# A change to a kernel

A Trainium2 kernel in raw Bass. Each change is traced through the code before it is run; then its result is given, and at the end why.

## The inputs

From the reference program:

~~~python
D_MODEL = 2048
BATCH = 1
SEQ = 256
DEPTH = 2
DEC_BATCH = 1
DEC_SEQ = 32
PAST_LEN = 256
CHUNK = 64
N_MIXERS = 2
N_LRU_LAYERS = (DEPTH + 1) // 2
N_POOL_LAYERS = DEPTH // 2
D_RNN = D_MODEL
LRU_HEADS = 8
LRU_BLOCK = D_RNN // LRU_HEADS
CONV_WIDTH = 4
LRU_C = 8.0
POOL_WINDOWS = (2, 4, 8, 16)
POOL_GROUPS = 4
POOL_GROUP_DIM = D_MODEL // POOL_GROUPS
POOL_STATE = max(POOL_WINDOWS) - 1
MOE_GROUPS = 4
MOE_EXPERTS_PER_GROUP = 4
N_EXPERTS = MOE_GROUPS * MOE_EXPERTS_PER_GROUP
MOE_TOP_K = 2
D_EXPERT = 512
DEEPNORM_ALPHA = (2.0 * DEPTH) ** 0.25
DEEPNORM_BETA = (8.0 * DEPTH) ** -0.25
LN_EPS = 1e-5
kernel_name = "hawk_pool_hmoe_stream_step"
F32 = jnp.float32
~~~

The reference program's inputs, by name, type and shape:

~~~text
x_prompt: float32 [1, 256, 2048]
x_sample: float32 [1, 32, 2048]
state_lru_h: float32 [1, 1, 2048]
state_lru_conv: float32 [1, 1, 3, 2048]
state_pool: float32 [1, 1, 15, 2048]
lru_w_in: float32 [1, 2048, 4096]
lru_conv_w: float32 [1, 4, 2048]
lru_conv_b: float32 [1, 2048]
lru_w_a: float32 [1, 8, 256, 256]
lru_b_a: float32 [1, 8, 256]
lru_w_x: float32 [1, 8, 256, 256]
lru_b_x: float32 [1, 8, 256]
lru_lambda: float32 [1, 2048]
lru_w_out: float32 [1, 2048, 2048]
pool_w: float32 [1, 4, 512, 512]
pool_scale: float32 [1, 2048]
ln_g: float32 [2, 2, 2048]
ln_b: float32 [2, 2, 2048]
moe_router_g_w: float32 [2, 2048, 4]
moe_router_g_b: float32 [2, 4]
moe_router_e_w: float32 [2, 2048, 16]
moe_router_e_b: float32 [2, 16]
moe_w_gate_up: float32 [2, 16, 2048, 1024]
moe_w_down: float32 [2, 16, 512, 2048]
~~~

## The kernel

This version passes the check below. Parts that the changes do not touch are left out, as marked.

~~~python
import numpy as np
import concourse.bass as bass
# ... lines 3 to 8 stand in the diff
AX = mybir.AxisListType
D = 2048
KD = D // 128
TP, TS = 256, 32
T = TP + TS
TILES = [(0, 128), (128, 128), (256, 32)]
HEADS = 8
CW = 4
TG = TP + TS + CW - 1
SEAM = TP + CW - 2
UX = TG + CW - 1
NG, NE = 4, 4
FE = 512
KF = FE // 128
# ... lines 23 to 28 stand in the diff
SLOT0 = 4
C_OUT = 3 * HEADS
# ... lines 31 to 41 stand in the diff
def dmas_of(n):
    return 2 if n < C_OUT and n % 3 == 2 else 1
def ready_at(n):
# ... lines 45 to 50 stand in the diff
    def start(self, i, per):
        self.i, self.per, self.n = i, per, 0
    def __call__(self, ins):
        self.n += 1
        ins.then_inc(self.sem, 1)
# ... lines 56 to 58 left out
def encoder_step(nc, A, O):
    ctx = ExitStack()
    with ctx:
        def sb(name, shape, dt=F32):
            return ctx.enter_context(nc.sbuf_tensor(name, shape, dt))
        def sem(name):
# ... lines 65 to 73 stand in the diff
        ident = sb("ident", [128, 128])
        ones = sb("ones", [128, 128])
        onesd = sb("onesd", [128, 128])
        before = sb("before", [128, 128])
        iota_i = sb("iota_i", [128, 128], I32)
# ... lines 79 to 85 stand in the diff
        half_bx = sb("half_bx", [128, KD])
# ... lines 87 to 100 left out
        gate4 = sb("gate4", [128, 3, 4])
# ... lines 102 to 110 left out
        slotno = sb("slotno", [128, 3, 1])
        route_f = sb("route_f", [128, 8])
        route_i = sb("route_i", [1, 2, 8], I32)
        ps = ctx.enter_context(nc.psum_tensor("ps", [128, 8, 512], F32))
        def carve(tensor, at, *shape):
            n = int(np.prod(shape))
            v = tensor[:, at:at + n]
# ... lines 118 to 148 stand in the diff
        lam_exp = sem("lam_exp")
        vself = sem("vself")
        tr_full = [sem(f"tr_full{i}") for i in range(4)]
# ... lines 152 to 164 left out
        var_ready = [sem(f"var_ready{i}") for i in range(4)]
# ... lines 166 to 172 stand in the diff
        ex_out = [sem(f"ex_out{i}") for i in two]
# ... lines 174 to 187 stand in the diff
        cst_done, cstT_full, cstT_ready = sem("cst_done"), sem("cstT_full"), sem("cstT_ready")
        pst_full, pst_copied = sem("pst_full"), sem("pst_copied")
        pext_ready, pool_diff = sem("pext_ready"), sem("pool_diff")
        out_st, out_y = sem("out_st"), sem("out_y")
# ... lines 192 to 198 left out
        def ring_at(n):
            return ring[:, slot_of(n), :]
        block = ctx.enter_context(nc.Block())
        @block.sync
        def _(eng):
# ... lines 204 to 207 left out
            def lru_head(h, hh, it):
                for j in range(3):
# ... lines 210 to 219 left out
                    else:
                        if it is not None:
                            need = eng.snap(it * 6 + (n - NSLOT + 1))
                            eng.wait_ge(chunks_done, need)
                        for a, w in enumerate((w_a, w_x)):
                            src = w[bass.ds(h * (256 * 256), 256 * 256)]\
                                .rearrange("(k p j) -> p k j", k=2, p=128)
                            eng.dma_start(dst[:, a * 512:(a + 1) * 512].rearrange("p (k j) -> p k j", k=2), src)\
                               .then_inc(ring_ready[slot_of(n)], 16)
# ... lines 229 to 234 left out
            for i in range(N_OUT):
                n = C_OUT + i
# ... lines 237 to 250 stand in the diff
                        n += 1
            extra = 0
            for l, base in enumerate((C_MOE0, C_MOE1)):
# ... lines 254 to 264 stand in the diff
                with eng.If(n_win > NG):
                    with eng.Fori(NG, n_win) as w:
# ... lines 267 to 270 left out
                if l == 0:
                    extra = eng.snap(n_win - NG)
# ... lines 273 to 279 left out
        def _(eng):
            eng.memset(ident[:, :], 0.0).then_inc(consts, 1)
            eng.memset(before[:, :], 1.0).then_inc(consts, 1)
            eng.memset(ones[:, :], 1.0).then_inc(consts, 1)
            eng.memset(onesd[:, :], 1.0 / D).then_inc(consts, 1)
            eng.wait_ge(consts, 4)
            eng.affine_select(out=ident[:, :], in_=ident[:, :], compare_op=ALU.not_equal, fill=1.0, base=0,
                              pattern=[[-1, 128]], channel_multiplier=1).then_inc(consts, 1)
# ... lines 288 to 299 stand in the diff
            rows(V_CW, A["lru_conv_w"].rearrange("l w (b p) -> (l w b) p", p=128))
            rows(V_CB, A["lru_conv_b"].rearrange("l (b p) -> (l b) p", p=128))
# ... lines 302 to 304 left out
            rows(V_LNG, A["ln_g"].rearrange("l j (b p) -> (l j b) p", p=128))
            rows(V_LNB, A["ln_b"].rearrange("l j (b p) -> (l j b) p", p=128))
# ... lines 307 to 320 stand in the diff
                        continue
                    i, q = n // 4, n % 4
                    t0, m = TILES[i]
                    eng.wait_ge(tr_full[which], n + 1)
# ... lines 325 to 327 left out
                    else:
# ... lines 329 to 344 stand in the diff
            eng.activation(mark[0:1, 31:32], tiny[0:1, 0:1], ACT.Copy).then_inc(ri_read, 1)
            with eng.Fori(0, HEADS // 2) as it:
                for hh in range(2):
                    h = it * 2 + hh
                    eng.wait_ge(chunks_done, it * 6 + (3 * hh + 1))
# ... lines 350 to 354 left out
                    eng.wait_ge(chunks_done, it * 6 + (3 * hh + 2))
                    eng.wait_ge(head_done, it * 2 + (hh + 1))
                    eng.activation(GS[:, :, 0:T], ps[:, 2:4, 0:T], ACT.Square).then_inc(gsq_ready, 1)
# ... lines 358 to 395 left out
            def moe(l):
# ... lines 397 to 402 left out
                if l == 0:
                    eng.wait_ge(cstT_full, 1)
                    eng.activation(cstT[:, :], ps[:, 2, 0:128], ACT.Copy).then_inc(cstT_ready, 1)
# ... lines 406 to 408 left out
                    for j, o in enumerate(dst):
                        eng.dma_start(o.rearrange("(b p) -> b p", p=128), cstT[j:128:8, :]).then_inc(out_st, 16)
# ... lines 411 to 432 stand in the diff
                if l == 0:
                    act_extra.append(eng.snap(n_win - NG))
            act_extra = []
# ... lines 436 to 449 stand in the diff
            layer_norm(3, 3)
            evacuate_x(3, False, range(12))
            eng.wait_ge(out_st, 160)
        @block.tensor
# ... lines 454 to 464 stand in the diff
                    t0, m = TILES[i]
                    if to_feature and q == 0:
                        eng.wait_ge(x_in[i], 16)
                    if n >= 4 and which in (0, 3):
                        eng.wait_ge((tr_act if n % 2 == 0 else tr_dve)[which], (n - 4) // 2 + 1)
                    elif n >= 4:
                        eng.wait_ge(tr_act[which], n - 3)
                    for b in range(4):
                        k = 4 * q + b
                        if to_feature:
                            last = nc.tensor.transpose(ps[:, 4 + n % 4, b * 128:b * 128 + m],
                                                       xtok[0:m, i, k * 128:(k + 1) * 128], ident[0:m, 0:m])
                        else:
# ... lines 478 to 495 stand in the diff
            with eng.Fori(0, HEADS // 2) as it:
                for hh in range(2):
                    for j in range(2):
                        n = 3 * hh + j
                        eng.wait_ge(ring_ready[slot_of(n)], it * (16 * dmas_of(n)) + ready_at(n))
                        if j == 1:
                            eng.wait_ge(gelu_done, it * 2 + (hh + 1))
                        wv = ring_at(n).rearrange("p (k c) -> p k c", c=256)
                        for b in range(2):
                            if j == 0:
                                eng.wait_ge(u_copied, it * 4 + (2 * hh + b + 1))
                            for k in range(KD):
                                last = mm(ps[:, 2 * j + b, 0:T], wv[:, k, b * 128:(b + 1) * 128], xT[:, k, :],
# ... lines 509 to 522 left out
            for i in range(N_OUT):
                n = C_OUT + i
                eng.wait_ge(ring_ready[slot_of(n)], ready_at(n))
                if i >= 3:
                    eng.wait_ge(z_ready[0], 2 * (i - 2))
                wv = ring_at(n).rearrange("p (k c) -> p k c", c=256)
                for b in range(2):
                    for k in range(KD):
                        last = mm(ps[:, (2 * i + b) % 6, 0:T], wv[:, k, b * 128:(b + 1) * 128], yT[:, k, :],
                                  start=(k == 0), stop=(k == KD - 1))
                last.then_inc(chunks_done, 1)
            def layer_norm(n):
                for k in range(KD):
                    eng.wait_ge(sq_ready[n], k + 1)
                    mm(ps[:, 6, 0:T], onesd[:, :], sq[:, k % 2, :], start=(k == 0), stop=(k == KD - 1))\
                        .then_inc(sq_used[n], 1)
# ... lines 539 to 544 stand in the diff
                    for k in range(KD):
                        if i == 0:
                            eng.wait_ge(x_ready[2 * l], k + 1)
                        last = mm(o, xT[:, k, t0:t0 + m], wrT[:, l, :, k], start=False, stop=(k == KD - 1))
                last.then_inc(lg_done[l], 1)
# ... lines 550 to 555 left out
                for j in range(3):
                    last = mm(ps[:, 1, 16:20], ones[:, :], Gh[:, j, :], start=(j == 0), stop=(j == 2))
                last.then_inc(cnt_done[l], 1)
                transpose_x(1 + l, False, range(4, 12))
                if l == 0:
                    eng.wait_ge(cst_done, 1)
# ... lines 562 to 632 stand in the diff
                    pe_extra.append(eng.snap(n_win - NG))
            pe_extra = []
            layer_norm(0)
# ... lines 636 to 649 stand in the diff
                eng.wait_ge(pool_diff, g + 1)
                eng.wait_ge(ring_ready[slot_of(n)], pe_extra[0] * 64 + ready_at(n))
                wv = ring_at(n)[:, 0:2048].rearrange("p (k j) -> p k j", k=4)
                if g >= 1:
                    eng.wait_ge(z_ready[2], 4 * g)
                for b in range(4):
                    for k in range(4):
# ... lines 657 to 663 stand in the diff
            eng.wait_ge(x_ready[3], KD)
            transpose_x(3, False)
        @block.vector
        def _(eng):
            V = nc.vector
            link = SelfOrder(eng, vself)
            TS_, TT_, STT = V.tensor_scalar, V.tensor_tensor, V.scalar_tensor_tensor
            def evacuate_x(which, to_feature, part=range(12)):
                for n in part:
# ... lines 673 to 675 left out
                    t0, m = TILES[i]
# ... lines 677 to 685 left out
            def signal(s, n=1):
                marks.append(0)
                c = len(marks)
                V.memset(mark[0:1, c:c + 1], 0.0).then_inc(s, n)
# ... lines 690 to 700 left out
            signal(uext_free, 1)
            signal(gelu_done, 1)
# ... lines 703 to 712 stand in the diff
            TS_(half_bx[:, :], prmT[:, V_BX * KD:(V_BX + 1) * KD], 0.5, None, ALU.mult)
# ... lines 714 to 803 left out
            def moe(l):
# ... lines 805 to 868 left out
                for x in range(MORE):
                    link(TS_(t4[:, :], mbase[:, :], float(x), None, ALU.is_le))
                    link(TT_(t4[:, :], t4[:, :], gidx[:, :], ALU.mult))
# ... lines 872 to 914 stand in the diff
                eng.wait_ge(zall[1 + 2 * l], 1)
# ... lines 916 to 924 stand in the diff
                    STT(z[:, k, :], ps[:, b, 0:T], prmT[:, c:c + 1], z[:, k, :], ALU.mult, ALU.add)\
# ... lines 926 to 931 left out
            eng.wait_ge(x_ready[1], KD)
            Ls = PW + TP
            for g in range(NG):
                win = 2 << g
# ... lines 936 to 942 stand in the diff
# ... lines 943 to 966 left out
_INS = ["x_prompt", "x_sample", "state_lru_h", "state_lru_conv", "state_pool", "lru_w_in", "lru_conv_w", "lru_conv_b",
        "lru_w_a", "lru_b_a", "lru_w_x", "lru_b_x", "lru_lambda", "lru_w_out", "pool_w", "pool_scale", "ln_g", "ln_b",
        "moe_router_g_w", "moe_router_g_b", "moe_router_e_w", "moe_router_e_b", "moe_w_gate_up", "moe_w_down"]
_OUTS = [("y_prompt", (1, TP, D)), ("y_sample", (1, TS, D)), ("lru_h_prompt", (1, 1, D)),
# ... lines 971 to 977 left out
    A = {name: nc.dram_tensor(f"in_{name}", arrays[f"in_{name}"].shape, F32, kind="ExternalInput").ap() for name in _INS}
    O = {name: nc.dram_tensor(f"out_{name}", shape, F32, kind="ExternalOutput").ap() for name, shape in _OUTS}
# ... lines 980 to 982 left out
~~~

## The check

Each version is built for the chip and then run in the instruction-level simulator with its race detector on. The run must end, and the outputs must be finite and agree with the reference within bounds. A version can fail by a data race, a semaphore race, a deadlock, NaN or inf, wrong values, a read of memory that it has not written, or a refusal by the build. The simulator fills memory that was never written with NaN and refuses most reads of bytes that still belong to an earlier tile. The race detector takes semaphore waits and drains, with what follows from them, as order. Queue order serves between TensorE's matmuls and transposes, except in the row-tile case below; on another engine it does not order a compute instruction's write after an earlier compute instruction's read, whatever the distance. It also counts as data races, when nothing orders them, two engines on one PSUM bank and 32-partition quadrant, reads included; two matmuls from different row tiles of one tiling mode into one bank and quadrant; and two Pool instructions in which different Q7 cores both read or both write the same 16 partitions, the cores being counted from each operand's start partition. A wait on an engine's compute instruction covers its earlier compute instructions. Most reads of SBUF or PSUM bytes last written under another tensor's name are refused, padding included.

## Change 1, to the kernel above

~~~diff
--- before.py
+++ after.py
@@ -3,6 +3,7 @@
 from concourse import mybir
 from contextlib import ExitStack
 F32 = mybir.dt.float32
+F32R = mybir.dt.float32r
 I32 = mybir.dt.int32
 ALU = mybir.AluOpType
 ACT = mybir.ActivationFunctionType
@@ -23,6 +24,7 @@
 W = 96
 MORE = T // (W + 1)
 PW = 15
+PT = TS + PW
 ALPHA = 4.0 ** 0.25
 EPS = 1e-5
 NSLOT, SLOT = 6, 4096
@@ -31,11 +33,19 @@
 N_OUT = 8
 C_MOE0 = C_OUT + N_OUT
 PER_WIN = 24
+DN_WIN = 8
 C_POOL = C_MOE0 + NG * PER_WIN
 C_MOE1 = C_POOL + NG
-GU_DONE = [4, 8, 14, 20]
-DN_DONE = [10, 16, 22, 24]
+DONE_MOE0 = C_MOE0
+DONE_POOL = DONE_MOE0 + NG * DN_WIN
+DONE_MOE1 = DONE_POOL + NG
+NPART, PART = 4, 512
+PARTS_CHUNK = SLOT // PART
+PARTS_GU = 4 * PARTS_CHUNK
+PARTS_WIN = NE * PARTS_GU
 WINDOW_ORDER = [("gu", 0), ("gu", 1), ("dn", 0), ("gu", 2), ("dn", 1), ("gu", 3), ("dn", 2), ("dn", 3)]
+KINDS = [kind for kind, e in WINDOW_ORDER for _ in range(4 if kind == "gu" else 2)]
+WINDOW_POS = {we: sum(4 if k == "gu" else 2 for k, _ in WINDOW_ORDER[:i]) for i, we in enumerate(WINDOW_ORDER)}
 V_CW, V_CB, V_BA, V_BX, V_LAM, V_LNG, V_LNB, V_SCALE, V_H0, V_CONV0 = 0, 4, 5, 6, 7, 8, 12, 16, 17, 18
 def slot_of(n):
     return (n + SLOT0) % NSLOT
@@ -45,6 +55,7 @@
     return 16 * sum(dmas_of(m) for m in range(n % NSLOT, n + 1, NSLOT))
 LRU_LINKS = 28
 MOE_LINKS = 5
+CREDIT = 16
 class SelfOrder:
     def __init__(self, eng, sem):
         self.eng, self.sem, self.n, self.i, self.per = eng, sem, 0, None, 0
@@ -65,9 +76,9 @@
             return ctx.enter_context(nc.semaphore(name))
         ring = sb("ring", [128, NSLOT, SLOT])
         xT = sb("xT", [128, KD, T])
-        z = sb("z", [128, KD, T])
+        z = xT
         xtok = sb("xtok", [128, 3, D])
-        arena = sb("arena", [128, 7616])
+        arena = sb("arena", [128, 4096])
         prmT = sb("prmT", [128, 24 * KD])
         wrT = sb("wrT", [128, 2, 20, KD])
         brow = sb("brow", [1, 2, 20])
@@ -79,7 +90,7 @@
         iota_f = sb("iota_f", [128, 128])
         valid = sb("valid", [128, 3, 1])
         rcount = sb("rcount", [128, 16])
-        poolpre = sb("poolpre", [128, KD, PW])
+        poolpre = sb("poolpre", [128, PW, KD])
         cst = sb("cst", [128, KD, 8])
         cstT = sb("cstT", [128, 128])
         half_ba = sb("half_ba", [128, KD])
@@ -118,31 +129,35 @@
             names = " ".join("abc"[:len(shape)])
             kw = {"abc"[i]: s for i, s in enumerate(shape[1:], 1)}
             return v.rearrange(f"p ({names}) -> p {names}", **kw) if len(shape) > 1 else v
-        xg = carve(arena, 0, KD, W)
-        osb = carve(arena, 1536, D)
-        act = [carve(arena, 3584 + 384 * i, KF, W) for i in range(2)]
-        th = carve(arena, 4352, KF * W)
-        P = carve(arena, 5120, 3, W)
-        S = carve(arena, 5408, T)
-        gbc = carve(arena, 5696, NE, W)
-        grep = arena[:, 6080:7616].rearrange("p (i e c) -> p i e c", i=3, e=NE)
+        whi = sb("whi", [128, NPART, PART], F32R)
+        wlo = sb("wlo", [128, NPART, PART], F32R)
+        xhi = sb("xhi", [128, KD, W], F32R)
+        xlo = sb("xlo", [128, KD, W], F32R)
+        osb = carve(arena, 0, D)
+        act = [carve(arena, 2048 + 384 * i, KF, W) for i in range(2)]
+        th = carve(arena, 2816, FE)
+        P = carve(arena, 3328, 3, W)
+        S = carve(arena, 3616, T)
+        gslot = carve(arena, 3904, NE)
         prow = carve(sq[:, :, :].rearrange("p a t -> p (a t)"), 0, 3, 128)
-        wrow = [(arena[0:16, l * 2560:l * 2560 + 512].rearrange("k (p g) -> k p g", g=4),
-                 arena[0:16, l * 2560 + 512:(l + 1) * 2560].rearrange("k (p g) -> k p g", g=16)) for l in range(2)]
-        pstrow = arena[0:PW, 5120:5120 + D]
-        prow_out = arena[0:PW, 0:2 * D].rearrange("r (s d) -> r s d", s=2)
-        zf = z[:, :, :].rearrange("p k t -> p (k t)")
-        UC, GG, GS, TR, TX, AA, TL = [carve(zf, i * 2 * TG, 2, TG) for i in range(7)]
+        xTf = xT[:, :, :].rearrange("p k t -> p (k t)")
+        wbase = [arena, xTf]
+        wrow = [(b[0:16, 0:512].rearrange("k (p g) -> k p g", g=4),
+                 b[0:16, 512:2560].rearrange("k (p g) -> k p g", g=16)) for b in wbase]
+        pstrow = arena[0:120, 2560:2816].rearrange("r (a p) -> r a p", a=2)
+        prow_out = arena[0:PT, 0:D]
+        UC, GG, GS, TR, TX, AA, TL = [carve(arena, i * 2 * TG, 2, TG) for i in range(7)]
         xtf = xtok[:, :, :].rearrange("p i d -> p (i d)")
         yT = carve(xtf, 0, KD, T)
         PX = PW + TP + PW + TS
         pext, pa, pb = [carve(xtf, i * 4 * PX, 4, PX) for i in range(3)]
         pdiff = [carve(xtf, 12 * PX + i * 4 * T, 4, T) for i in range(2)]
         x_in = [sem(f"x_in{i}") for i in range(3)]
-        prm_in, wr_in, pst_in = sem("prm_in"), sem("wr_in"), sem("pst_in")
+        prm_in, wr_in, pst_in, brow_in = sem("prm_in"), sem("wr_in"), sem("pst_in"), sem("brow_in")
         consts = sem("consts")
         ring_ready = [sem(f"ring_ready{i}") for i in range(NSLOT)]
         chunks_done = sem("chunks_done")
+        hi_ready, lo_ready, parts_used = sem("hi_ready"), sem("lo_ready"), sem("parts_used")
         init_tr = sem("init_tr")
         init_cp = sem("init_cp")
         derived = sem("derived")
@@ -166,7 +181,7 @@
         std_ready = [sem(f"std_ready{i}") for i in range(4)]
         norm_q = [sem(f"norm_q{i}") for i in range(4)]
         x_ready = [sem(f"x_ready{i}") for i in range(4)]
-        ax_ready = [sem(f"ax_ready{i}") for i in range(3)]
+        ax_ready = [sem(f"ax_ready{i}") for i in range(2)]
         two = range(2)
         lg_done = [sem(f"lg_done{i}") for i in two]
         ex_in = [sem(f"ex_in{i}") for i in two]
@@ -174,14 +189,13 @@
         oh_ready = [sem(f"oh_ready{i}") for i in two]
         cnt_done = [sem(f"cnt_done{i}") for i in two]
         route_ready = [sem(f"route_ready{i}") for i in two]
-        grep_ready = [sem(f"grep_ready{i}") for i in two]
         P_ready = [sem(f"P_ready{i}") for i in two]
         aux_full = [sem(f"aux_full{i}") for i in two]
         aux_act = [sem(f"aux_act{i}") for i in two]
         aux_dve = [sem(f"aux_dve{i}") for i in two]
         th_ready = [sem(f"th_ready{i}") for i in two]
-        gu_free = [sem(f"gu_free{i}") for i in two]
-        act_ready = [sem(f"act_ready{i}") for i in two]
+        gated = [sem(f"gated{i}") for i in two]
+        xhi_ready = [sem(f"xhi_ready{i}") for i in two]
         o_act = [sem(f"o_act{i}") for i in two]
         o_dve = [sem(f"o_dve{i}") for i in two]
         vmoe = [sem(f"vmoe{i}") for i in two]
@@ -237,14 +251,28 @@
                 eng.wait_ge(chunks_done, n - NSLOT + 1)
                 eng.dma_start(ring_at(n).rearrange("p (k c) -> p k c", c=256), w_out[:, :, i * 256:(i + 1) * 256])\
                    .then_inc(ring_ready[slot_of(n)], 16)
-            def window_loads(l, group, seq, base):
+            def window_loads(l, group, seq, base, first=False):
+                def snap(v):
+                    return v if isinstance(v, int) else eng.snap(v)
                 n = base
+                done = DONE_MOE0 if l == 0 else DONE_MOE1
                 for kind, e in WINDOW_ORDER:
                     for c in range(4 if kind == "gu" else 2):
                         w, per_expert, k = (gu_w[l], D * 2 * FE, 4) if kind == "gu" else (dn_w[l], FE * D, 2)
-                        at = eng.snap(group * (NE * per_expert) + (e * per_expert + c * 128 * SLOT))
-                        need = eng.snap(seq * PER_WIN + (n - NSLOT + 1))
-                        eng.wait_ge(chunks_done, need)
+                        at = snap(group * (NE * per_expert) + (e * per_expert + c * 128 * SLOT))
+                        p = n - base
+                        last = (p - NSLOT) % PER_WIN
+                        before_w = 0 if p >= NSLOT else 1
+                        upto = KINDS[:last + 1]
+                        dn_need = snap(seq * DN_WIN + (done + upto.count("dn") - before_w * DN_WIN))
+                        lo_need = snap(seq * PARTS_WIN + (l * NG * PARTS_WIN + CREDIT + PARTS_CHUNK *
+                                           (upto.count("gu") - before_w * KINDS.count("gu"))))
+                        if first and before_w:
+                            eng.wait_ge(chunks_done, snap(seq * DN_WIN + (done - NSLOT + 1 + p)))
+                        elif KINDS[last] == "dn":
+                            eng.wait_ge(chunks_done, dn_need)
+                        else:
+                            eng.wait_ge(lo_ready, lo_need)
                         src = w[bass.ds(at, 128 * SLOT)].rearrange("(k p f) -> p k f", k=k, p=128)
                         dst = ring_at(n).rearrange("p (k f) -> p k f", k=k)
                         eng.dma_start(dst, src).then_inc(ring_ready[slot_of(n)], 16)
@@ -254,11 +282,16 @@
                 if l == 1:
                     for g in range(NG):
                         n = C_POOL + g
-                        need = eng.snap(extra * PER_WIN + (n - NSLOT + 1))
-                        eng.wait_ge(chunks_done, need)
+                        if g < 2:
+                            lo_need = eng.snap(extra * PARTS_WIN + (CREDIT + NG * PARTS_WIN - (1 - g) * PARTS_CHUNK))
+                            eng.wait_ge(lo_ready, lo_need)
+                        else:
+                            need = eng.snap(extra * DN_WIN + (DONE_POOL - 4 + (g - 1)))
+                            eng.wait_ge(chunks_done, need)
                         eng.dma_start(ring_at(n)[:, 0:2048].rearrange("p (k j) -> p k j", k=4), pool_w[g])\
                            .then_inc(ring_ready[slot_of(n)], 16)
-                with eng.Fori(0, NG) as w:
+                window_loads(l, 0, extra, base, first=True)
+                with eng.Fori(1, NG) as w:
                     window_loads(l, eng.snap(w + 0), eng.snap(w + extra), base)
                 eng.wait_ge(route_ready[l], 1)
                 n_win = eng.value_load(route_i[0:1, l, 0:1], min_val=NG, max_val=NG + MORE)
@@ -288,12 +321,20 @@
             eng.affine_select(out=before[:, :], in_=before[:, :], compare_op=ALU.is_gt, fill=0.0, base=0,
                               pattern=[[1, 128]], channel_multiplier=-1).then_inc(consts, 1)
             eng.iota(iota_i[:, :], pattern=[[1, 128]], base=0, channel_multiplier=0).then_inc(consts, 1)
-            for n in range(3):
+            for l in two:
+                eng.wait_ge(tr_full[1 + l], 12)
                 for k in range(KD):
-                    eng.wait_ge(x_ready[n], k + 1)
-                    eng.tensor_scalar(z[:, k, :], xT[:, k, :], ALPHA, None, ALU.mult).then_inc(ax_ready[n], 1)
+                    eng.tensor_scalar(xT[:, k, :], xT[:, k, :], ALPHA, None, ALU.mult).then_inc(ax_ready[l], 1)
         @block.scalar
         def _(eng):
+            for l in two:
+                eng.dma_start(wbase[l][0:16, 0:512],
+                              A["moe_router_g_w"][l].rearrange("(k p) g -> k (p g)", p=128)).then_inc(wr_in, 16)
+                eng.dma_start(wbase[l][0:16, 512:2560],
+                              A["moe_router_e_w"][l].rearrange("(k p) g -> k (p g)", p=128)).then_inc(wr_in, 16)
+            prows = A["state_pool"][0, 0].rearrange("r (k p) -> (r k) p", p=128)
+            for a in range(2):
+                eng.dma_start(pstrow[:, a, :], prows[a * 120:(a + 1) * 120, :]).then_inc(pst_in, 16)
             def rows(v, src):
                 r0, q = (v % 8) * KD, v // 8
                 eng.dma_start(prow[r0:r0 + src.shape[0], q, :], src).then_inc(prm_in, 16)
@@ -307,14 +348,6 @@
             rows(V_SCALE, A["pool_scale"].rearrange("l (b p) -> (l b) p", p=128))
             rows(V_H0, A["state_lru_h"].rearrange("l n (b p) -> (l n b) p", p=128))
             rows(V_CONV0, A["state_lru_conv"].rearrange("l n w (b p) -> (l n w b) p", p=128))
-            for l in two:
-                eng.dma_start(arena[0:16, l * 2560:l * 2560 + 512],
-                              A["moe_router_g_w"][l].rearrange("(k p) g -> k (p g)", p=128)).then_inc(wr_in, 16)
-                eng.dma_start(arena[0:16, l * 2560 + 512:(l + 1) * 2560],
-                              A["moe_router_e_w"][l].rearrange("(k p) g -> k (p g)", p=128)).then_inc(wr_in, 16)
-                eng.dma_start(brow[0:1, l, 0:4], A["moe_router_g_b"][l:l + 1, :]).then_inc(wr_in, 16)
-                eng.dma_start(brow[0:1, l, 4:20], A["moe_router_e_b"][l:l + 1, :]).then_inc(wr_in, 16)
-            eng.dma_start(pstrow, A["state_pool"][0, 0]).then_inc(pst_in, 16)
             def evacuate_x(which, to_feature, part):
                 for n in part:
                     if n % 2 and which in (0, 3):
@@ -329,16 +362,19 @@
                         o = xtok[0:m, i, q * 512:(q + 1) * 512]
                         s = ps[0:m, 4 + n % 4, :]
                     eng.activation(o, s, ACT.Copy).then_inc(tr_act[which], 1)
-            eng.wait_ge(init_tr, 1)
+            for l in two:
+                eng.dma_start(brow[0:1, l, 0:4], A["moe_router_g_b"][l:l + 1, :]).then_inc(brow_in, 16)
+                eng.dma_start(brow[0:1, l, 4:20], A["moe_router_e_b"][l:l + 1, :]).then_inc(brow_in, 16)
+            for l in two:
+                eng.wait_ge(init_tr, 1 + l)
+                eng.activation(wrT[:, l, :, :].rearrange("p j k -> p (j k)"), ps[:, 1 + l, 0:320], ACT.Copy)\
+                   .then_inc(init_cp, 1)
+            eng.wait_ge(init_tr, 3)
+            eng.activation(poolpre[:, :, :].rearrange("p r k -> p (r k)"), ps[:, 3, 0:KD * PW], ACT.Copy)\
+               .then_inc(init_cp, 1)
+            eng.wait_ge(init_tr, 4)
             eng.activation(prmT[:, 0:336], ps[:, 0, 0:336], ACT.Copy).then_inc(init_cp, 1)
             evacuate_x(0, True, range(12))
-            for l in two:
-                eng.wait_ge(init_tr, 2 + l)
-                eng.activation(wrT[:, l, :, :].rearrange("p j k -> p (j k)"), ps[:, 1 + l, 0:320], ACT.Copy)\
-                   .then_inc(init_cp, 1)
-            eng.wait_ge(init_tr, 4)
-            eng.activation(poolpre[:, :, :].rearrange("p k r -> p (k r)"), ps[:, 3, 0:KD * PW], ACT.Copy)\
-               .then_inc(init_cp, 1)
             eng.wait_ge(derived, 1)
             eng.activation(sp[1][:, :], sp[0][:, :], ACT.Exp, scale=-1.0).then_inc(lam_exp, 1)
             eng.activation(mark[0:1, 30:31], tiny[0:1, 0:1], ACT.Copy).then_inc(u_copied, 2)
@@ -411,22 +447,40 @@
                 eng.wait_ge(route_ready[l], 1)
                 n_win = eng.value_load(route_i[0:1, l, 0:1], min_val=NG, max_val=NG + MORE)
                 base = C_MOE0 if l == 0 else C_MOE1
+                done = DONE_MOE0 if l == 0 else DONE_MOE1
                 with eng.Fori(0, n_win) as w:
                     seq = w if l == 0 else w + act_extra[0]
-                    eng.wait_ge(aux_full[l], w * 22 + 1)
+                    def high_parts(e, part):
+                        n0 = base + WINDOW_POS["gu", e]
+                        for q in part:
+                            n, at = n0 + q // PARTS_CHUNK, q % PARTS_CHUNK
+                            if at == 0:
+                                eng.wait_ge(ring_ready[slot_of(n)], seq * 64 + ready_at(n))
+                            eng.wait_ge(parts_used, seq * PARTS_WIN + ((l * NG + 0) * PARTS_WIN + e * PARTS_GU + q + 1))
+                            eng.activation(whi[:, q % NPART, :], ring_at(n)[:, at * PART:(at + 1) * PART], ACT.Copy)\
+                               .then_inc(hi_ready, 1)
+                    def transposed(e):
+                        eng.wait_ge(aux_full[l], w * 26 + (7 + e))
+                        eng.activation(act[e % 2][:, :, :].rearrange("p f w -> p (f w)"), ps[:, 6 + e % 2, 0:KF * W],
+                                       ACT.Copy).then_inc(aux_act[l], 1)
+                    high_parts(0, range(NPART))
+                    eng.wait_ge(aux_full[l], w * 26 + 1)
                     eng.activation(S[0:W, :], ps[0:W, 6, 0:T], ACT.Copy).then_inc(aux_act[l], 1)
-                    eng.wait_ge(aux_full[l], w * 22 + 2)
-                    eng.activation(gbc[:, :, :], ps[:, 7, 0:NE * W].rearrange("p (e w) -> p e w", e=NE), ACT.Copy,
-                                   scale=0.5).then_inc(aux_act[l], 1)
+                    eng.wait_ge(aux_full[l], w * 26 + 2)
+                    eng.activation(gslot[0:W, :], ps[0:W, 7, 0:NE], ACT.Copy, scale=0.5).then_inc(aux_act[l], 1)
                     for q in range(4):
-                        eng.wait_ge(aux_full[l], w * 22 + (3 + q))
-                        eng.activation(xg[:, 4 * q:4 * q + 4, :],
+                        eng.wait_ge(aux_full[l], w * 26 + (3 + q))
+                        eng.activation(xhi[:, 4 * q:4 * q + 4, :],
                                        ps[:, 6 + q % 2, 0:4 * W].rearrange("p (k w) -> p k w", k=4), ACT.Copy)\
-                           .then_inc(aux_act[l], 1)
+                           .then_inc(xhi_ready[l], 1)
                     for e in range(NE):
-                        eng.wait_ge(chunks_done, seq * PER_WIN + (base + GU_DONE[e]))
-                        eng.activation(th[:, :], ps[:, 0, 0:KF * W], ACT.Tanh, scale=0.5).then_inc(th_ready[l], 1)
-                    eng.wait_ge(chunks_done, seq * PER_WIN + (base + DN_DONE[3]))
+                        high_parts(e, range(NPART if e == 0 else 0, PARTS_GU))
+                        if e >= 1:
+                            transposed(e - 1)
+                        eng.wait_ge(parts_used, seq * PARTS_WIN + (l * NG * PARTS_WIN + NPART + (e + 1) * PARTS_GU))
+                        eng.activation(th[0:W, :], ps[0:W, 0, :], ACT.Tanh, scale=0.5).then_inc(th_ready[l], 1)
+                    transposed(3)
+                    eng.wait_ge(chunks_done, seq * DN_WIN + (done + DN_WIN))
                     for b in range(2):
                         last = eng.activation(osb[0:W, b * 512:(b + 1) * 512], ps[0:W, 2 + b, :], ACT.Copy)
                     last.then_inc(o_act[l], 1)
@@ -436,14 +490,13 @@
             layer_norm(0, 0)
             moe(0)
             layer_norm(1, 1)
-            for n in range(8):
-                s, q = n // 4, n % 4
-                eng.wait_ge(pst_full, n + 1)
-                eng.activation(prow_out[:, s, q * 512:(q + 1) * 512], ps[0:PW, 4 + n % 4, :], ACT.Copy)\
+            for q in range(4):
+                eng.wait_ge(pst_full, q + 1)
+                eng.activation(prow_out[:, q * 512:(q + 1) * 512], ps[0:PT, 4 + q, :], ACT.Copy)\
                    .then_inc(pst_copied, 1)
-            eng.wait_ge(pst_copied, 8)
-            eng.dma_start(O["pool_prompt"][0, 0], prow_out[:, 0, :]).then_inc(out_st, 16)
-            eng.dma_start(O["pool_sample"][0, 0], prow_out[:, 1, :]).then_inc(out_st, 16)
+            eng.wait_ge(pst_copied, 4)
+            eng.dma_start(O["pool_prompt"][0, 0], prow_out[0:PW, :]).then_inc(out_st, 16)
+            eng.dma_start(O["pool_sample"][0, 0], prow_out[TS:PT, :]).then_inc(out_st, 16)
             layer_norm(2, 2)
             eng.wait_ge(out_st, 160)
             moe(1)
@@ -454,11 +507,6 @@
         def _(eng):
             mm = nc.tensor.matmul
             eng.wait_ge(consts, 7)
-            eng.wait_ge(prm_in, 160)
-            for q in range(3):
-                r = 128 if q < 2 else 80
-                last = nc.tensor.transpose(ps[:, 0, q * 128:q * 128 + r], prow[0:r, q, :], ident[0:r, 0:r])
-            last.then_inc(init_tr, 1)
             def transpose_x(which, to_feature, part=range(12)):
                 for n in part:
                     i, q = n // 4, n % 4
@@ -478,18 +526,22 @@
                             last = nc.tensor.transpose(ps[0:m, 4 + n % 4, b * 128:(b + 1) * 128],
                                                        xT[:, k, t0:t0 + m], ident[:, :])
                     last.then_inc(tr_full[which], 1)
-            transpose_x(0, True)
-            eng.wait_ge(wr_in, 128)
+            eng.wait_ge(wr_in, 64)
             for l in two:
                 for j in range(20):
                     src = wrow[l][0][:, :, j] if j < 4 else wrow[l][1][:, :, j - 4]
                     last = nc.tensor.transpose(ps[:, 1 + l, j * 16:(j + 1) * 16], src, ident[0:16, 0:16])
                 last.then_inc(init_tr, 1)
-            eng.wait_ge(pst_in, 16)
-            for k in range(KD):
-                last = nc.tensor.transpose(ps[:, 3, k * PW:(k + 1) * PW], pstrow[:, k * 128:(k + 1) * 128],
-                                           ident[0:PW, 0:PW])
+            eng.wait_ge(pst_in, 32)
+            for a in range(2):
+                last = nc.tensor.transpose(ps[:, 3, a * 120:(a + 1) * 120], pstrow[:, a, :], ident[0:120, 0:120])
             last.then_inc(init_tr, 1)
+            eng.wait_ge(prm_in, 160)
+            for q in range(3):
+                r = 128 if q < 2 else 80
+                last = nc.tensor.transpose(ps[:, 0, q * 128:q * 128 + r], prow[0:r, q, :], ident[0:r, 0:r])
+            last.then_inc(init_tr, 1)
+            transpose_x(0, True)
             eng.wait_ge(tr_act[0], 6)
             eng.wait_ge(tr_dve[0], 6)
             eng.wait_ge(init_cp, 4)
@@ -539,6 +591,8 @@
                 eng.wait_ge(zsum_ready[n], 1)
                 mm(ps[:, 7, 0:T], onesd[:, :], zsum[:, :], start=True, stop=True).then_inc(stat_done[n], 1)
             def moe(l):
+                if l == 0:
+                    eng.wait_ge(brow_in, 64)
                 for i, (t0, m) in enumerate(TILES):
                     o = ps[0:m, 0, i * 32:i * 32 + 20]
                     mm(o, ones[0:1, 0:m], brow[0:1, l, :], start=True, stop=False)
@@ -562,71 +616,90 @@
                     nc.tensor.transpose(ps[:, 2, 0:128], cst[:, :, :].rearrange("p b j -> p (b j)"), ident[:, :])\
                         .then_inc(cstT_full, 1)
                 base = C_MOE0 if l == 0 else C_MOE1
-                eng.wait_ge(grep_ready[l], 1)
                 eng.wait_ge(tr_act[1 + l], 12)
                 eng.wait_ge(route_ready[l], 1)
                 n_win = eng.value_load(route_i[0:1, l, 0:1], min_val=NG, max_val=NG + MORE)
                 with eng.Fori(0, n_win) as w:
                     seq = w if l == 0 else w + pe_extra[0]
+                    def gate_up(e, chunks):
+                        if chunks[0] == 0:
+                            eng.wait_ge(gated[l], w * 4 + (e + 1))
+                        for c in chunks:
+                            if e == 0:
+                                eng.wait_ge(aux_dve[l], w * 20 + (3 + c))
+                            for q in range(c * PARTS_CHUNK, (c + 1) * PARTS_CHUNK):
+                                k, half, buf = q // 2, q % 2, q % NPART
+                                eng.wait_ge(lo_ready, seq * PARTS_WIN + (l * NG * PARTS_WIN + CREDIT + e * PARTS_GU + q + 1))
+                                o = ps[0:W, half, :]
+                                mm(o, xhi[:, k, :], whi[:, buf, :], start=(k == 0), stop=False)
+                                mm(o, xlo[:, k, :], whi[:, buf, :], start=False, stop=False)
+                                mm(o, xhi[:, k, :], wlo[:, buf, :], start=False, stop=(k == KD - 1))\
+                                    .then_inc(parts_used, 1)
+                    def transpose_act(e):
+                        eng.wait_ge(gated[l], w * 4 + (e + 2))
+                        if e < 2:
+                            eng.wait_ge(aux_dve[l], w * 20 + (5 + e))
+                        else:
+                            eng.wait_ge(aux_act[l], w * 6 + (1 + e))
+                        for f in range(KF):
+                            last = nc.tensor.transpose(ps[:, 6 + e % 2, f * W:(f + 1) * W],
+                                                       th[0:W, f * 128:(f + 1) * 128], ident[0:W, 0:W])
+                        last.then_inc(aux_full[l], 1)
+                    def down(e, chunks):
+                        if chunks[0] == 0:
+                            eng.wait_ge(aux_act[l], w * 6 + (3 + e))
+                            if e == 0:
+                                eng.wait_ge(o_act[l], w + 1)
+                                eng.wait_ge(o_dve[l], w + 1)
+                        for c in chunks:
+                            n = base + WINDOW_POS["dn", e] + c
+                            eng.wait_ge(ring_ready[slot_of(n)], seq * 64 + ready_at(n))
+                            wv = ring_at(n).rearrange("p (k f) -> p k f", k=2)
+                            for kk in range(2):
+                                for j in range(4):
+                                    last = mm(ps[0:W, 2 + j, :], act[e % 2][:, 2 * c + kk, :],
+                                              wv[:, kk, j * 512:(j + 1) * 512],
+                                              start=(e == 0 and c == 0 and kk == 0),
+                                              stop=(e == 3 and c == 1 and kk == 1))
+                            last.then_inc(chunks_done, 1)
                     eng.wait_ge(P_ready[l], w + 1)
-                    eng.wait_ge(aux_dve[l], w * 16 + 1)
+                    eng.wait_ge(aux_dve[l], w * 20 + 1)
                     for i, (t0, m) in enumerate(TILES):
                         last = nc.tensor.transpose(ps[0:W, 6, t0:t0 + m], P[0:m, i, :], ident[0:m, 0:m])
                     last.then_inc(aux_full[l], 1)
-                    eng.wait_ge(aux_dve[l], w * 16 + 2)
-                    for e in range(NE):
-                        for i in range(3):
-                            last = mm(ps[:, 7, e * W:(e + 1) * W], grep[:, i, e, :], P[:, i, :],
-                                      start=(i == 0), stop=(i == 2))
+                    eng.wait_ge(aux_dve[l], w * 20 + 2)
+                    for i in range(3):
+                        last = mm(ps[0:W, 7, 0:NE], P[:, i, :], gate4[:, i, :], start=(i == 0), stop=(i == 2))
                     last.then_inc(aux_full[l], 1)
                     for q in range(4):
-                        eng.wait_ge(aux_act[l], w * 6 + (1 + q))
+                        if q < 2:
+                            eng.wait_ge(aux_act[l], w * 6 + (1 + q))
+                        else:
+                            eng.wait_ge(aux_dve[l], w * 20 + (1 + q))
                         for b in range(4):
                             k = 4 * q + b
                             for i in range(3):
                                 last = mm(ps[:, 6 + q % 2, b * W:(b + 1) * W], xtok[:, i, k * 128:(k + 1) * 128],
                                           P[:, i, :], start=(i == 0), stop=(i == 2))
                         last.then_inc(aux_full[l], 1)
-                    n = base
-                    for kind, e in WINDOW_ORDER:
-                        if kind == "gu":
-                            eng.wait_ge(gu_free[l], w * 4 + (e + 1))
-                            for c in range(4):
-                                if e == 0:
-                                    eng.wait_ge(aux_act[l], w * 6 + (3 + c))
-                                eng.wait_ge(ring_ready[slot_of(n)], seq * 64 + ready_at(n))
-                                wv = ring_at(n).rearrange("p (k f) -> p k f", k=4)
-                                for f in range(8):
-                                    for kk in range(4):
-                                        last = mm(ps[:, f // 4, (f % 4) * W:(f % 4 + 1) * W],
-                                                  wv[:, kk, f * 128:(f + 1) * 128], xg[:, 4 * c + kk, :],
-                                                  start=(c == 0 and kk == 0 and f % 4 == 0),
-                                                  stop=(c == 3 and kk == 3), skip_group_check=True)
-                                last.then_inc(chunks_done, 1)
-                                n += 1
-                        else:
-                            eng.wait_ge(act_ready[l], w * 4 + (e + 1))
-                            if e == 0:
-                                eng.wait_ge(o_act[l], w + 1)
-                                eng.wait_ge(o_dve[l], w + 1)
-                            for c in range(2):
-                                eng.wait_ge(ring_ready[slot_of(n)], seq * 64 + ready_at(n))
-                                wv = ring_at(n).rearrange("p (k f) -> p k f", k=2)
-                                for kk in range(2):
-                                    for j in range(4):
-                                        last = mm(ps[0:W, 2 + j, :], act[e % 2][:, 2 * c + kk, :],
-                                                  wv[:, kk, j * 512:(j + 1) * 512],
-                                                  start=(e == 0 and c == 0 and kk == 0),
-                                                  stop=(e == 3 and c == 1 and kk == 1))
-                                last.then_inc(chunks_done, 1)
-                                n += 1
+                    gate_up(0, range(4))
+                    for e in range(3):
+                        gate_up(e + 1, range(3))
+                        transpose_act(e)
+                        gate_up(e + 1, range(3, 4))
+                        if e < 2:
+                            down(e, range(2))
+                    down(2, range(1))
+                    transpose_act(3)
+                    down(2, range(1, 2))
+                    down(3, range(2))
                     eng.wait_ge(o_act[l], w + 2)
                     eng.wait_ge(o_dve[l], w + 2)
                     for j in range(KD):
                         if j < 2:
                             eng.wait_ge(aux_act[l], w * 6 + (5 + j))
                         else:
-                            eng.wait_ge(aux_dve[l], w * 16 + (j + 1))
+                            eng.wait_ge(aux_dve[l], w * 20 + (5 + j))
                         mm(ps[:, 6 + j % 2, 0:T], osb[0:W, j * 128:(j + 1) * 128], S[0:W, :], start=True, stop=True)\
                             .then_inc(aux_full[l], 1)
                 if l == 0:
@@ -636,14 +709,10 @@
             moe(0)
             layer_norm(1)
             eng.wait_ge(x_ready[1], KD)
-            for n in range(8):
-                s, q = n // 4, n % 4
-                t0 = (TP if s == 0 else T) - PW
-                if n >= 4:
-                    eng.wait_ge(pst_copied, n - 3)
+            for q in range(4):
                 for b in range(4):
-                    last = nc.tensor.transpose(ps[0:PW, 4 + n % 4, b * 128:(b + 1) * 128],
-                                               xT[:, 4 * q + b, t0:t0 + PW], ident[:, :])
+                    last = nc.tensor.transpose(ps[0:PT, 4 + q, b * 128:(b + 1) * 128], xT[:, 4 * q + b, T - PT:T],
+                                               ident[:, :])
                 last.then_inc(pst_full, 1)
             for g in range(NG):
                 n = C_POOL + g
@@ -657,7 +726,7 @@
                         last = mm(ps[:, b, 0:T], wv[:, k, b * 128:(b + 1) * 128], pdiff[g % 2][:, k, :],
                                   start=(k == 0), stop=(k == 3))
                 last.then_inc(chunks_done, 1)
-            eng.wait_ge(pst_copied, 8)
+            eng.wait_ge(pst_copied, 4)
             layer_norm(2)
             moe(1)
             layer_norm(3)
@@ -703,10 +772,12 @@
             signal(head_done, 1)
             for l in two:
                 signal(aux_dve[l], 2)
-                signal(gu_free[l], 1)
+                signal(gated[l], 1)
                 signal(o_act[l], 1)
                 signal(o_dve[l], 1)
-            eng.wait_ge(init_cp, 1)
+            signal(lo_ready, CREDIT)
+            signal(parts_used, NPART)
+            eng.wait_ge(init_cp, 4)
             lam = prmT[:, V_LAM * KD:(V_LAM + 1) * KD]
             STT(sp[0][:, :], lam, -1.0, lam, ALU.mult, ALU.max).then_inc(derived, 1)
             TS_(half_ba[:, :], prmT[:, V_BA * KD:(V_BA + 1) * KD], 0.5, None, ALU.mult)
@@ -872,43 +943,49 @@
                     link(STT(t4[:, :], more[:, :], float(x), t4[:, :], ALU.is_gt, ALU.mult))
                     link(V.tensor_reduce(route_f[:, 1 + x:2 + x], t4[:, :], AX.X, ALU.add))
                 V.tensor_copy(route_i[0:1, l, :], route_f[0:1, :]).then_inc(route_ready[l], 1)
-                for i in range(3):
-                    for e in range(NE):
-                        ins = TS_(grep[:, i, e, :], ones[:, :], gate4[:, i, e:e + 1], None, ALU.mult)
-                ins.then_inc(grep_ready[l], 1)
-                eng.wait_ge(ax_ready[2 * l], KD)
+                def one_hot():
+                    for i in range(3):
+                        ins = TS_(P[:, i, :], iota_f[:, 0:W], slotno[:, i, :], None, ALU.is_equal)
+                    return ins.then_inc(P_ready[l], 1)
+                one_hot()
+                eng.wait_ge(ax_ready[l], KD)
                 eng.wait_ge(route_ready[l], 1)
                 n_win = eng.value_load(route_i[0:1, l, 0:1], min_val=NG, max_val=NG + MORE)
                 base = C_MOE0 if l == 0 else C_MOE1
+                done = DONE_MOE0 if l == 0 else DONE_MOE1
                 with eng.Fori(0, n_win) as w:
                     seq = w if l == 0 else w + dve_extra[0]
                     lk = SelfOrder(eng, vmoe[l])
                     lk.start(w, MOE_LINKS)
-                    eng.wait_ge(chunks_done, seq * PER_WIN + (base - PER_WIN + 1))
-                    for i in range(3):
-                        ins = TS_(P[:, i, :], iota_f[:, 0:W], slotno[:, i, :], None, ALU.is_equal)
-                    ins.then_inc(P_ready[l], 1)
-                    eng.wait_ge(P_ready[l], w + 1)
-                    lk(TS_(slotno[:, :, :], slotno[:, :, :], -float(W), None, ALU.add))
+                    def low_parts(e, part):
+                        n0 = base + WINDOW_POS["gu", e]
+                        for q in part:
+                            n, at = n0 + q // PARTS_CHUNK, q % PARTS_CHUNK
+                            eng.wait_ge(hi_ready, seq * PARTS_WIN + (l * NG * PARTS_WIN + e * PARTS_GU + q + 1))
+                            TT_(wlo[:, q % NPART, :], ring_at(n)[:, at * PART:(at + 1) * PART],
+                                whi[:, q % NPART, :].bitcast(F32), ALU.subtract).then_inc(lo_ready, 1)
+                    low_parts(0, range(NPART))
+                    for q in range(4):
+                        eng.wait_ge(xhi_ready[l], w * 4 + (q + 1))
+                        TT_(xlo[:, 4 * q:4 * q + 4, :], ps[:, 6 + q % 2, 0:4 * W].rearrange("p (k w) -> p k w", k=4),
+                            xhi[:, 4 * q:4 * q + 4, :].bitcast(F32), ALU.subtract).then_inc(aux_dve[l], 1)
                     for e in range(NE):
+                        low_parts(e, range(NPART if e == 0 else 0, PARTS_GU))
                         eng.wait_ge(th_ready[l], w * 4 + (e + 1))
-                        prev = DN_DONE[e - 2] if e >= 2 else DN_DONE[e + 2] - PER_WIN
-                        eng.wait_ge(chunks_done, seq * PER_WIN + (base + prev))
-                        a = act[e % 2]
-                        af = a.rearrange("p f w -> p (f w)")
-                        lk(STT(af, th[:, :], 1.0, ps[:, 0, 0:KF * W], ALU.add, ALU.mult))
-                        TT_(af, af, ps[:, 1, 0:KF * W], ALU.mult).then_inc(gu_free[l], 1)
-                        eng.wait_ge(gu_free[l], w * 4 + (e + 2))
+                        lk(STT(th[0:W, :], th[0:W, :], 1.0, ps[0:W, 0, :], ALU.add, ALU.mult))
                         if e == 0:
                             eng.wait_ge(aux_act[l], w * 6 + 2)
-                        TT_(a, a,
-                            gbc[:, e, :].unsqueeze(1).to_broadcast([128, KF, W]), ALU.mult).then_inc(act_ready[l], 1)
-                    eng.wait_ge(chunks_done, seq * PER_WIN + (base + DN_DONE[3]))
+                        STT(th[0:W, :], th[0:W, :], gslot[0:W, e:e + 1], ps[0:W, 1, :], ALU.mult, ALU.mult)\
+                            .then_inc(gated[l], 1)
+                    lk(TS_(slotno[:, :, :], slotno[:, :, :], -float(W), None, ALU.add))
+                    one_hot()
+                    eng.wait_ge(P_ready[l], w + 2)
+                    eng.wait_ge(chunks_done, seq * DN_WIN + (done + DN_WIN))
                     for b in range(2, 4):
                         ins = V.tensor_copy(osb[0:W, b * 512:(b + 1) * 512], ps[0:W, 2 + b, :])
                     ins.then_inc(o_dve[l], 1)
                     for j in range(KD):
-                        eng.wait_ge(aux_full[l], w * 22 + (7 + j))
+                        eng.wait_ge(aux_full[l], w * 26 + (11 + j))
                         TT_(z[:, j, :], z[:, j, :], ps[:, 6 + j % 2, 0:T], ALU.add).then_inc(aux_dve[l], 1)
                     lk.check()
                 signal(zall[1 + 2 * l], 1)
@@ -916,9 +993,8 @@
                 if l == 0:
                     dve_extra.append(eng.snap(n_win - NG))
             def pool_add(g, extra):
-                if g == 0:
-                    eng.wait_ge(ax_ready[1], KD)
-                eng.wait_ge(chunks_done, extra * PER_WIN + (C_POOL + g + 1))
+                link(TS_(z[:, 4 * g:4 * g + 4, :], xT[:, 4 * g:4 * g + 4, :], ALPHA, None, ALU.mult))
+                eng.wait_ge(chunks_done, extra * DN_WIN + (DONE_POOL + g + 1))
                 for b in range(4):
                     k = 4 * g + b
                     c = V_SCALE * KD + k
@@ -936,7 +1012,7 @@
                 blk = slice(4 * g, 4 * g + 4)
                 V.memset(pext[:, :, 0:PW], 0.0)
                 V.tensor_copy(pext[:, :, PW:Ls], xT[:, blk, 0:TP])
-                V.tensor_copy(pext[:, :, Ls:Ls + PW], poolpre[:, blk, :])
+                V.tensor_copy(pext[:, :, Ls:Ls + PW], poolpre[:, :, blk].rearrange("p r k -> p k r"))
                 link(V.tensor_copy(pext[:, :, Ls + PW:PX], xT[:, blk, TP:T]))
                 src = pext
                 for j in range(g + 1):
~~~

### Trace

1. Hunks in order.
 - F32R, PT=47, DN_WIN=8, DONE_* and the part counters are added, with CREDIT=16.
 - `z = xT`; arena shrinks to 4096; poolpre becomes [128, PW, KD].
 - whi/wlo/xhi/xlo (float32r) are new. LRU scratch moves to arena, and wrow[1] sits in xT.
 - Semaphores brow_in, hi_ready, lo_ready, parts_used, gated, xhi_ready are added; ax_ready drops to two.
 - Sync: ring waits use chunks_done (down only) and lo_ready.
 - Pool: scales xT in place after tr_full[1+l].
 - Scalar: start loads move, the hi copies are added, one pst transpose set replaces two.
 - Tensor: start order, slot-major gate/up in three float32r products, th transposes, pst banks 4..7.
 - Vector: lo subtracts, one_hot, gating, and `pool_add` scales z itself.

2. Space, in bytes per partition. z frees 18432 and arena frees 14080. whi+wlo take 16384 and xhi+xlo take 12288. The net is 3840 less. LRU scratch is 7*2*291 = 4074 words, which fits 4096.

3. Start. Is wrow[1], inside xT, overwritten before it is read? PE transposes wrow, then pstrow, then prow, and only then `transpose_x(0, True)`. Evacuations into xT wait for tr_full[0], whose increments follow those reads. Counts: wr_in 4*16=64, pst_in 32, brow_in 64. The 240 pst rows are r*16+k, matching poolpre's (r k). DVE's `wait_ge(init_cp, 4)` precedes scratch writes to arena. Closed.

4. Ring reuse. KINDS has down at positions 8,9,14,15,20..23.
 - l=0, window 1, p=0: last=18, a gate/up chunk and the 15th. lo_need = 128+16-8 = 136. Window 0 brings lo_ready to 16+120=136 at that chunk's end.
 - p=6: last=0 gives 16+8 above the window's base.
 - First window, l=0, p=0: 32-6+1=27, the old chunk 26's count. l=1, p=0: 63, which is dn3's first chunk. p=5: 68, the last pool chunk.
 - Pool chunks g=0,1 wait for gate/up chunks 15 and 16 (lo_ready); g=2,3 wait for 61 and 62.
 PE no longer reads gate/up slots. ACT's read precedes DVE's through hi_ready, so lo_ready covers both.

5. Parts. Part t needs parts_used ≥ t+1; the signal gives 4, so that means part t-4 is used. wlo's writer waits for hi_ready, behind that same wait. PE waits for lo_ready 16+t+1. The DVE credit of parts_used comes before any lo_ready part, so PE's increments are ordered after it. lo_ready has one incrementing engine.

6. Possible deadlock: ACT finishes all `high_parts(1, ...)` before `transposed(0)`. Parts 28..31 need uses 24..27, in PE's chunk 3 of expert 1, issued before `down(0)`, the first to need `transposed(0)`. Before that chunk, `transpose_act(0)` needs only gated w*4+2 and aux_dve w*20+5, which DVE gives before low_parts(1). No cycle.

7. Window counts. aux_full: 1+1+4+4+16=26; ACT uses 7+e and DVE 11+j. aux_dve: start 2, then 4+16=20. T0 waits for 5, T1 for 6; scatter j=2 waits for 7 (the first add); window 1 waits for 21 and 22, the last reads of banks 6 and 7. aux_act: 6, with T2 and T3 at 3 and 4 and scatter at 5 and 6. gated: 1 plus 4 a window. MOE_LINKS: four STT plus slotno =5. All agree.

8. th, act and P. ACT's next Tanh waits for all parts of e+1, and PE transposed th before that expert's chunk 3. act[0] for e=2 is written after T2, which follows down(0). Is slotno's in-place write ordered after the first one_hot's read? DVE waits for xhi_ready, ACT for aux_full, and PE for P_ready w+1, so yes. The first one_hot now precedes the route_ready wait, but the `link` calls in the MORE loop stand between it and the earlier DVE writes.

9. Operands. Both matmul operands are float32r, and each 512-column output is one bank; half 0 uses bank 0 and half 1 bank 1, so the two open groups do not share a bank. q//2 and q%2 match a (k, 1024) row split at 512. Each DVE subtract or STT has at most one PSUM tensor.

10. MoE scaling in place. Pool waits for `tr_full[1 + l]` at 12. The router matmuls and the x transposes on PE come before that, and DVE's adds wait for ax_ready[l]. Closed for xT's PE readers.

11. Pool layer. DVE's new line is `link(TS_(z[:, 4 * g:4 * g + 4, :], xT[:, 4 * g:4 * g + 4, :], ALPHA, ...))`, and it stands before `eng.wait_ge(chunks_done, extra * DN_WIN + (DONE_POOL + g + 1))`. Since z is xT, it overwrites xT blocks 4g..4g+3. Who else reads them? PE: after `eng.wait_ge(x_ready[1], KD)` it runs `transpose(ps[0:PT, 4 + q, ...], xT[:, 4 * q + b, T - PT:T], ident)`. For q=0 that reads blocks 0..3, columns 241..287. DVE starts from the same x_ready[1] wait, so neither waits for the other.

12. Does anything order these for g=0? The transposes increment pst_full, and the printed waits on pst_full and pst_copied are on ACT and PE. PE then waits for pool_diff, which is DVE to PE, the wrong direction. The chunks_done wait in pool_add(0) would cover the transposes, but it stands after the write. Calls of pool_add are in lines 943-966, left out. PE's wait `z_ready[2], 4 * g` at g=1 requires pool_add(0) before the second pool chunk can complete. An earlier DVE chunks_done wait in those unchanged lines would have to carry the old PER_WIN counting, which the change replaced everywhere it shows. In the old code z was a separate tensor, so DVE had no reason there to wait for PE's reads of xT.

13. For g=1, 2, 3 the order exists: pool_add(0) has by then waited for pool chunk 0, issued on PE after all four transpose sets, and a wait on an engine's compute instruction covers its earlier compute instructions. Only g=0 is open. The Trainium skill's overview page says the engines are independent and meet only through semaphores; DVE's long pooling work before the write is timing, not order.

14. Pool outputs. Rows 0..14 are columns 241..255 and rows 32..46 are 273..287, both correct; out_st still totals 160, and ACT waits for it before osb reuses prow_out.

15. Weighing. The counters, slots and float32r splitting close. What stays open is DVE's scaling of xT blocks 0..3 in pool_add(0) against PE's pool-state transposes of the same bytes: a write after a read on two engines with no semaphore between them. A detector that takes only waits and drains, with what follows from them, as order between engines should report it whatever the timing. The remaining doubt is an unseen wait in lines 943-966. The forecast is a data race.

Verdict before the run: it fails with a data race (chance of passing: 18 in 100).

### Result

The version failed with a data race.

~~~text
RaceCondition: Single-core race (core 0)
WRITE(xT) without proper synchronization with prior op READ(xT) which is PE instruction #3205, but this WRITE is only synchronized with PE instructions through #3204.
Prior Instruction I-4853 :  PE Matmult wait:S[x_ready1]>=16 out=[dt.float32@ps_set+2048:[[4096, 47], [1, 128]]] in=[dt.float32@ident_set:[[128, 128], [1, 128]], dt.float32@xT_set+241:[[4608, 128], [1, 47]]] start_tensor_calc=True stop_tensor_calc=True is_transpose=True tile_size=(128, 64) tile_position=(0, 0) 
Current Instruction I-7674 : DVE TensorScalarPtr wait:S[pool_diff]>=2 out=[dt.float32@xT_set:[[4608, 128], [1, 1152]]] in=[dt.float32@xT_set:[[4608, 128], [1, 1152]], 1.4142135623730951] op0=AluOpType.mult reverse0=False op1=AluOpType.bypass reverse1=False apply_transpose=False is_tensor_scalar_addr=False is_scalar_tensor_tensor=False is_tensor_tensor_scan=False negate_second_output=False  update:S[vself]++1
~~~

## Trying a fix

Steps 11 to 13 found this: I-4853 is PE's first pool-state transpose, reading xT at column 241; I-7674 is pool_add(0)'s ALPHA scaling of xT blocks 0..3. DVE needs a wait on pst_full before that write. Count g + 1 covers the transposes of the group's four blocks.

~~~diff
--- before.py
+++ after.py
@@ -994,4 +994,5 @@
                     dve_extra.append(eng.snap(n_win - NG))
             def pool_add(g, extra):
+                eng.wait_ge(pst_full, g + 1)
                 link(TS_(z[:, 4 * g:4 * g + 4, :], xT[:, 4 * g:4 * g + 4, :], ALPHA, None, ALU.mult))
                 eng.wait_ge(chunks_done, extra * DN_WIN + (DONE_POOL + g + 1))
~~~

PE raises pst_full once after each q, whose transposes read blocks 4q..4q+3, so the new wait orders each scaling after them. These increments need only x_ready[1], and banks 4..7 need no evacuation between the four, so no cycle arises. PE alone increments the semaphore, in order, and no other count moves. The remaining risk is a fault in the second MoE or the last layer norm that the early stop hid; its printed ring and part counts agree on recount. Chance of passing: 85 in 100.

The patched version passed the check.

The run confirms that the race is gone and that no second fault stood behind it in the simulator; the patched version was not run on a chip. The patch cures the fault and gives up the unordered scaling of blocks 0..3. Only its wait for g=0 is new order, as step 13 shows. Moving the `chunks_done` wait above the scaling should also mend it, since PE issues the pool chunks after all four transpose sets; that was not run.

## Why change 1 failed

The rule is the check's own: the detector takes semaphore waits and drains as order, and such order must stand before the overwrite. In the passing kernel z was a separate tensor and Pool wrote the scaled values there, so the scaling did not overwrite these blocks. The Trainium skill's architecture page calls unsynced access a real hazard: a chip could emit pool state scaled by ALPHA, though DVE's pooling work may hide it in time (not run).

The trace in hindsight. Steps 11 and 12 decided it and hold. Step 13's narrowing to g=0 agrees with the message. Step 12 rested partly on left-out lines, where the calls of `pool_add` stand; the message settles that doubt, since it shows that no earlier wait covered the transposes. The patched version adds one line and passes, so the counters, ring slots, in-place MoE scaling and float32r parts hold in the simulator as the change wrote them.

To carry over. When a change aliases a result tensor onto its input, list every earlier read of the bytes it overwrites, on the other engines and on the writing one, and check that waits or drains, direct or through other engines, order each read before the write. A wait that stands after the write does not order it.
